# A change to a kernel

A Trainium2 kernel in Tile. Each change is traced through the code before it is run; then its result is given, and at the end why.

## The inputs

From the reference program:

~~~python
D_MODEL = 1024
BATCH = 1
SEQ = 512
DEPTH = 1
CHUNK = 64
D_MIX = D_MODEL
HEAD_DIM = 64
ATT_WIDTH = 3 * D_MIX // 8
ATT_HEADS = ATT_WIDTH // HEAD_DIM
ATT_PAST_CHUNKS = 8
ATT_BAND = (ATT_PAST_CHUNKS + 1) * CHUNK
REL_CLIP = 128
ML_WIDTH = 3 * D_MIX // 8
ML_HEADS = ML_WIDTH // HEAD_DIM
CONV_WIDTH = 4
GLA_WIDTH = D_MIX - ATT_WIDTH - ML_WIDTH
GLA_HEADS = 4
GLA_DV = GLA_WIDTH // GLA_HEADS
GLA_DK = GLA_DV // 2
GLA_KW = GLA_HEADS * GLA_DK
GLA_RANK = 16
GLA_TAU = 16.0
IN_SPLITS = (ATT_WIDTH, ATT_WIDTH, ATT_WIDTH, ATT_WIDTH,
             ML_WIDTH, ML_WIDTH, ML_WIDTH, ML_WIDTH, ML_HEADS, ML_HEADS, ML_WIDTH,
             GLA_KW, GLA_KW, GLA_WIDTH, GLA_RANK, GLA_WIDTH)
D_IN = sum(IN_SPLITS)
EPS = 1e-6
NEG = -1e30
MLA_HEADS = 8
QK_NOPE_DIM = 64
QK_ROPE_DIM = 32
QK_HEAD_DIM = QK_NOPE_DIM + QK_ROPE_DIM
V_HEAD_DIM = 64
Q_LORA_RANK = 256
KV_LORA_RANK = 128
ROPE_THETA = 10000.0
Q_BLOCK = 128
MLA_OUT = MLA_HEADS * V_HEAD_DIM
RWKV_HEADS = 8
def setup_inputs(seed=0):
    out = dict(first_inputs(seed))
    for name, value in second_inputs(seed + 1).items():
        if name != "x":
            out[name + "_2"] = value
    return out
def setup_inputs(seed=0):
    import zlib
    import numpy as np
    out = dict(_drawn_inputs(seed))
    spreads = {}
    factors = {'b_alpha': 2.772,
     'rel_bias': 7.004,
     'q_norm_g_2': 3.966,
     'kv_norm_g_2': 3.301,
     'mla_out_g_2': 4.472,
     'rwkv_w2_2': 8.0,
     'rwkv_a0_2': 4.002,
     'rwkv_a2_2': 4.034,
     'rwkv_k_k_2': 8.0,
     'rwkv_k_a_2': 5.991,
     'rwkv_gn_g_2': 6.605,
     'rwkv_gn_b_2': 7.302,
     'router_b_2': 3.964,
     'exp_b1_2': 8.0,
     'exp_b2_2': 6.427,
     'ln2_g_2': 2.809,
     'ln2_b_2': 2.863}
    for name, (base, spread) in spreads.items():
        noise = np.random.default_rng([zlib.crc32(name.encode()), seed]).standard_normal(out[name].shape)
        drawn = base * np.exp(spread * noise) if base else spread * noise
        out[name] = __import__('jax').numpy.asarray(drawn.astype(out[name].dtype))
    for name, factor in factors.items():
        out[name] = (out[name] * factor).astype(out[name].dtype)
    return out
~~~

## The kernel

This version passes the check below. Parts that the changes do not touch are left out, as marked.

~~~python
import numpy as np
from contextlib import ExitStack
from types import SimpleNamespace
import concourse.bass as bass
from concourse import mybir
F32 = mybir.dt.float32
F32R = mybir.dt.float32r
I32 = mybir.dt.int32
U32 = mybir.dt.uint32
U8 = mybir.dt.uint8
AF = mybir.ActivationFunctionType
OP = mybir.AluOpType
AX = mybir.AxisListType
PSUM = bass.MemoryType.PSUM
P = 128
S = 512
# ... lines 17 to 19 left out
KD = D // P
# ... lines 21 to 25 left out
TOPK = 4
# ... lines 27 to 29 left out
PLACES = [0] + [r for pair in zip(range(17, E), range(2, 17)) for r in pair]
# ... lines 31 to 51 left out
def constants():
# ... lines 53 to 56 left out
    pairs = lambda s: ((t // s % 2 == 0) & (u // s == t // s + 1)).astype(np.float32)
    half = lambda m, s, j: m.reshape(P, 64 // s, 2, s)[:, :, j].reshape(P, 64)
    gm = [half(pairs(s), s, 1) for s in LEVELS]
# ... lines 60 to 71 left out
    for n, sz in enumerate((16, 32)):
        xy[:, 2 * n + 1] = half(pairs(sz), sz, 1)
        xy[:, 2 * n] = half(pairs(sz).T, sz, 0)
# ... lines 75 to 84 left out
    c["bd2"] = np.kron(np.eye(2), np.ones((64, 64))).astype(np.float32)
# ... lines 86 to 91 left out
class K:
    def __init__(self, tc, nc, I, ctx):
        self.tc, self.nc, self.I, self.ctx = tc, nc, I, ctx
        self.uid = 0
    def pool(self, name, bufs=1, space=None, ctx=None, side=None):
# ... lines 97 to 102 left out
    def t(self, pool, shape, dt=F32, tag=None, bufs=None):
        self.uid += 1
        kw = {}
        if tag is not None:
            kw["tag"] = tag
        if bufs is not None:
            kw["bufs"] = bufs
        return pool.tile(list(shape), dt, name=f"{tag or 't'}_{self.uid}", **kw)
    def unit(self, src, nk, n, parts=None, after=(), gain=None):
        nc = self.nc
        assert nk * n <= self.usize
        raw = self.t(self.rawp, [P, self.usize], tag="raw")
# ... lines 115 to 121 left out
        hi, lo = parts
        with ExitStack() as order:
            for ins in after:
                order.enter_context(self.tc.issue_after(ins))
# ... lines 126 to 136 left out
    def stream(self, ctx, usize, raw, hi, lo, side="right"):
# ... lines 138 to 142 left out
def setup(k, ctx):
    nc, I = k.nc, k.I
# ... lines 145 to 156 left out
    k.ones = k.t(cp, [P, P], tag="ones")
    nc.vector.memset(k.ones, 1.0)
def transpose_split(k, psp, src, nk, hi, lo, scale=None, src_tag=None):
    nc = k.nc
    for kk in range(nk):
        ps = k.t(psp, [P, S], tag="ps")
# ... lines 163 to 165 left out
def evac_split(k, ps, hi, lo, sc=None):
# ... lines 167 to 171 left out
        nc.scalar.activation(hi, ps, AF.Identity, scale=sc)
        nc.vector.scalar_tensor_tensor(out=lo, in0=ps, scalar=sc, in1=hi.bitcast(F32), op0=OP.mult, op1=OP.subtract)
def block1(k):
    nc, I, tc = k.nc, k.I, k.tc
    st = ExitStack()
    with st:
# ... lines 178 to 186 left out
        with body:
            hp = k.pool("hn1", 1, None, body)
            hh = k.t(hp, [P, KD, S], F32R, tag="hh")
            hl = k.t(hp, [P, KD, S], F32R, tag="hl")
            with k.tc.tile_pool(name="x1", bufs=1) as xp:
# ... lines 192 to 198 left out
                for _ in range(WARM):
                    nc.tensor.matmul(warm[:, :P], k.ones, k.ones, start=True, stop=True)
# ... lines 201 to 209 left out
                transpose_split(k, psp, lambda t, kk: x[:, t, kk * P:(kk + 1) * P], KD, hh, hl,
# ... lines 211 to 215 left out
            def proj_T_pieces(c0, n, evac):
                nf = n // P
                us = [k.unit(w[:, i * 4:(i + 1) * 4, c0:c0 + n], 4, n) for i in range(2)]
                pss = [k.t(mmp, [P, S], tag="mm") for _ in range(nf)]
                for i, (uh, ul) in enumerate(us):
                    for f in range(nf):
                        for j in range(4):
                            kk = i * 4 + j
                            fs = slice(f * P, (f + 1) * P)
                            k.mm3(pss[f], uh[:, j, fs], ul[:, j, fs], hh[:, kk], hl[:, kk], kk == 0, kk == KD - 1)
# ... lines 226 to 237 left out
            def proj_tok_pieces(c0, n, evac):
# ... lines 239 to 242 left out
                pss = [k.t(mmp, [P, S], tag="mm") for _ in range(NT)]
                for i, (uh, ul) in enumerate(us):
                    for t in range(NT):
                        for j in range(kc):
                            kk = i * kc + j
                            ts = slice(t * P, (t + 1) * P)
                            k.mm3(pss[t][:, :n], hh[:, kk, ts], hl[:, kk, ts], uh[:, j], ul[:, j], kk == 0, kk == KD - 1)
# ... lines 250 to 257 left out
            with ExitStack() as c2:
                more = attention_inputs(k, a, proj_T_pieces, proj_tok_pieces, ap[0])
                gla(k, proj_T, proj_tok, psp, psb, y, c2, more)
                run_all(more)
# ... lines 262 to 306 left out
        pss = [k.t(mmp, [P, S], tag="mm") for _ in range(NT)]
# ... lines 308 to 318 left out
        pss = [k.t(mmp, [P, S], tag="mm") for _ in range(NT)]
# ... lines 320 to 330 left out
    k.nc.scalar.activation(th, ps, AF.Tanh, scale=0.5)
# ... lines 332 to 342 left out
def gla(k, proj_T, proj_tok, psp, psb, y, ctx, more):
    nc, I = k.nc, k.I
# ... lines 345 to 354 left out
        raw = k.t(mp, [P, nm], tag="raw")
# ... lines 356 to 435 left out
    together([levels()], more, FILL)
# ... lines 437 to 494 left out
                nc.vector.tensor_mul(sq, sq, h3(gain))
                nc.vector.scalar_tensor_tensor(out=h3(out[:, t]), in0=h3(G[:, t]), scalar=1.0, in1=sq, op0=OP.add, op1=OP.mult)
    return apply
def mlstm(k, proj_T, proj_tok, psp, psb, y, mp, mw, more, step, early):
    nc, I = k.nc, k.I
    gctx = ExitStack()
    tp = k.pool("mlt", 1, None, gctx)
    gate = k.t(mp, [P, NT, 38], tag="gate")
    nc.gpsimd.memset(gate, 0.0)
    A = y[:, :, 384:768]
    v = k.t(mp, [P, NT, 6, 65], tag="v")
    nc.gpsimd.memset(v, 1.0)
    gg = k.t(mp, [P, 384], tag="gg")
    nc.scalar.dma_start(gg, I["rv"][0:1, RV["ml_g"]].to_broadcast([P, 384]))
    nsel = k.t(mp, [38, 6, P], F32R, tag="nsel")
    nc.vector.scalar_tensor_tensor(
        out=nsel, in0=k.ident[0:38, 0:6].unsqueeze(2).to_broadcast([38, 6, P]), scalar=-1.0,
        in1=k.ident[0:38, 32:38].unsqueeze(2).to_broadcast([38, 6, P]), op0=OP.mult, op1=OP.subtract)
    def ev_o(t, ps):
        nc.scalar.copy(gate[:, t, 0:6], ps[:, 384:390])
        nc.scalar.copy(gate[:, t, 32:38], ps[:, 390:396])
        nc.scalar.activation(A[:, t], ps[:, :384], AF.Tanh, scale=0.5)
    proj_tok(2688, 396, ev_o)
    pg = k.t(psb, [P, S], tag="ps")
    for t in range(NT):
        nc.tensor.transpose(pg[:38, t * P:(t + 1) * P], gate[:, t], k.ident)
    lf = k.t(tp, [6, S], tag="lf")
    log_sigmoid(k, tp, lf, pg[32:38], S, slice(32, 38), k.pv[32:38, PV["bf"]])
    zero = k.t(mw, [P, S], tag="Dt")[0:6]
    nc.vector.memset(zero, 0.0)
    F = k.t(tp, [6, S], tag="F")
    nc.vector.tensor_tensor_scan(out=F, data0=lf, data1=zero, initial=0.0, op0=OP.add, op1=OP.add)
    um = k.t(tp, [38, S], tag="um")
    nc.gpsimd.memset(um, 0.0)
    M = k.t(tp, [P, S], tag="ls_a")[0:38]
    nc.gpsimd.memset(M, 0.0)
    nc.vector.scalar_tensor_tensor(out=um[0:6], in0=pg[0:6], scalar=k.pv[0:6, PV["bi"]], in1=F, op0=OP.add, op1=OP.subtract)
    nc.vector.tensor_tensor_scan(out=M[0:6], data0=um[0:6], data1=um[0:6], initial=0.0, op0=OP.max, op1=OP.max)
    nc.vector.tensor_add(um[32:38], F, M[0:6])
    Mr = k.t(mp, [38, S], F32R, tag="M")
    nc.vector.tensor_copy(Mr, M)
    nc.vector.tensor_sub(Mr[32:38], M[0:6], Mr[0:6])
    pu = k.t(psb, [P, S], tag="ps")
    for t in range(NT):
        nc.tensor.transpose(pu[:, t * 38:(t + 1) * 38], um[:, t * P:(t + 1) * P], k.ident[:38, :38])
    uT = k.t(mp, [P, NT, 38], tag="uT")
    nc.vector.tensor_copy(uT, pu[:, :NT * 38].rearrange("p (t n) -> p t n", t=NT))
    em = k.t(mp, [P, NT, 6], tag="em")
    nc.scalar.activation(em, uT[:, :, 32:38], AF.Exp, scale=-1.0)
    gctx.close()
    cw = k.t(mp, [P, 24], tag="cw")
    nc.vector.tensor_scalar_mul(cw, k.pv[:, PV["conv"]], 0.5)
    qk = k.t(mp, [P, 6, S], tag="qk")
    def conv(f0):
        def ev(f, ps):
            f = f0 + f
            c = k.t(mw, [P, S], tag="cv")
            th = k.t(mw, [P, S], tag="Dt")
            nc.scalar.activation(c, ps, AF.Identity, scale=cw[:, f * 4 + 3:f * 4 + 4])
            for j in (2, 1, 0):
                d = 3 - j
                nc.vector.scalar_tensor_tensor(out=c[:, d:], in0=ps[:, :S - d], scalar=cw[:, f * 4 + j:f * 4 + j + 1],
                                               in1=c[:, d:], op0=OP.mult, op1=OP.add)
            nc.scalar.activation(th, c, AF.Tanh)
            nc.vector.scalar_tensor_tensor(out=qk[:, f], in0=th, scalar=1.0, in1=c, op0=OP.add, op1=OP.mult)
        return ev
    for i in range(3):
        proj_T(1536 + 256 * i, 256, conv(2 * i))
    def ev_v(t, ps):
        nc.scalar.copy(v[:, t, :, 0:64], ps[:, :384].rearrange("p (h d) -> p h d", h=6))
    proj_tok(2304, 384, ev_v)
    num = k.t(mp, [P, NT, 6, 65], tag="num")
    pctx = ExitStack()
    pp = k.pool("mlp", 1, None, pctx)
    def pair(m):
        hh = (2 * m, 2 * m + 1)
        pm = []
        for h in hh:
            pm.append(k.t(psp, [P, S], tag="ps"))
            nc.tensor.matmul(pm[-1], nsel[:, h], Mr, start=True, stop=True)
# ... lines 575 to 581 stand in the diff
                                        base=0, channel_multiplier=-1)
            pss = [k.t(p_, [P, S], tag="ps") for p_ in (psp, psb)]
            for a, ps in enumerate(pss):
# ... lines 585 to 591 stand in the diff
                yield
        for a, h in enumerate(hh):
            po = k.t(psp, [P, S], tag="ps")
            for i in range(NT):
                for j in range(i + 1):
                    nc.tensor.matmul(po[:, i * 65:(i + 1) * 65], sd[a][j][:, (i - j) * P:(i - j + 1) * P], v[:, j, h],
                                     start=j == 0, stop=j == i)
# ... lines 599 to 608 stand in the diff
    nc.vector.scalar_tensor_tensor(out=rden, in0=num[:, :, :, 64], scalar=-1.0, in1=num[:, :, :, 64], op0=OP.mult, op1=OP.max)
    nc.vector.tensor_max(rden, rden, em)
    nc.vector.reciprocal(rden, rden)
    nc.vector.tensor_scalar_mul(gg, gg, 0.25)
    norm = head_norm(k, mw, num[:, :, :, 0:64], rden.rearrange("p t h -> p (t h)"), A, A, 6, gg)
    early(3084, 384)
    norm()
    def ev_g(t, ps):
        B = k.t(mw, [P, S], tag="cv")[:, :384]
        silu2(k, mw, B, ps[:, :384], 384, "Dt")
        nc.vector.tensor_mul(A[:, t], A[:, t], B)
    proj_tok(3084, 384, ev_g)
def attention_inputs(k, a, proj_T_pieces, proj_tok_pieces, ap):
    nc, I = k.nc, k.I
    qk = a.qk = k.t(ap, [P, 6, S], tag="qk")
    v = a.v = k.t(ap, [P, NT, 384], tag="v")
    bias = a.bias = k.t(ap, [P, 6, S], tag="bias")
    nc.scalar.dma_start(bias, I["relx"])
    for h in range(6):
        nc.gpsimd.memset(bias[0:64, h, S - 64:], NEG)
    def ev(f0):
        def e(f, ps):
            if f0 + f < 3:
                nc.scalar.mul(qk[:, f0 + f], ps, 0.125)
            else:
                nc.scalar.copy(qk[:, f0 + f], ps)
        return e
    for i in range(3):
        yield from proj_T_pieces(256 * i, 256, ev(2 * i))
    def ev_v(t, ps):
        nc.scalar.copy(v[:, t], ps[:, :384])
    yield from proj_tok_pieces(768, 384, ev_v)
def attention(k, a, psp, y, aw, step):
    nc = k.nc
    qk, v, bias = a.qk, a.v, a.bias
    def scores(i, m):
        pss = [k.t(psp, [P, S], tag="ps") for _ in range(2)]
        for a, ps in enumerate(pss):
            hs = slice(a * 64, a * 64 + 64)
            nc.tensor.matmul(ps[:, :(i + 1) * P], qk[hs, m, i * P:(i + 1) * P], qk[hs, 3 + m, :(i + 1) * P], start=True, stop=True)
        return pss
    def head(i, h, st):
        if h == 0:
            st.sums = k.t(aw, [P, 6], tag="sums")
        def out():
            if h == 0:
                st.po = k.t(psp, [P, S], tag="ps")
            return st.po[:, h * 64:(h + 1) * 64]
        if h % 2 == 0:
            st.ps = scores(i, h // 2)
        yield from softmax_pv(k, aw, psp, None, None, bias[:, h], lambda j: v[:, j, h * 64:(h + 1) * 64], out,
                              st.sums[:, h:h + 1], i, 1.0, st.ps[h % 2])
        if h % 2:
            step()
        if h == 5:
            nc.vector.reciprocal(st.sums, st.sums)
            nc.vector.tensor_mul(y[:, i, 0:384].rearrange("p (h d) -> p h d", h=6),
                                 st.po[:, :384].rearrange("p (h d) -> p h d", h=6),
                                 st.sums.unsqueeze(2).to_broadcast([P, 6, 64]))
    for i in range(NT):
        st = SimpleNamespace()
        for h in range(6):
            run_all(head(i, h, st))
def attention_gate(k, proj_tok_pieces, y, aw):
    nc = k.nc
    def ev_g(t, ps):
        g = k.t(aw, [P, S], tag="s")[:, :384]
        silu2(k, aw, g, ps[:, :384], 384, "pT")
        o = y[:, t, 0:384]
        nc.vector.scalar_tensor_tensor(out=o, in0=o, scalar=0.5, in1=g, op0=OP.mult, op1=OP.mult)
    return proj_tok_pieces(1152, 384, ev_g)
def softmax_pv(k, pool, psp, qT, kT, bias, v, out, total, i, scale, ps=None):
    nc = k.nc
    L = (i + 1) * P
    if ps is None:
        ps = k.t(psp, [P, S], tag="ps")
        nc.tensor.matmul(ps[:, :L], qT, kT[:, :L], start=True, stop=True)
    s = k.t(pool, [P, S], tag="s")
    mx = k.t(pool, [P, 1], tag="mx")
    nc.vector.tensor_tensor_reduce(out=s[:, :L], in0=ps[:, :L], in1=bias[:, S - L:], scale=1.0, scalar=-3.0e38,
                                   op0=OP.add, op1=OP.max, accum_out=mx)
    nc.vector.tensor_scalar_mul(mx, mx, -scale)
    nc.scalar.activation(s[:, :L], s[:, :L], AF.Exp, bias=mx, scale=scale, accum_out=total)
    yield
    pt = k.t(psp, [P, S], tag="ps")
    for j in range(i + 1):
        nc.tensor.transpose(pt[:, j * P:(j + 1) * P], s[:, j * P:(j + 1) * P], k.ident)
    pT = k.t(pool, [P, S], tag="pT")
    nc.any.tensor_copy(pT[:, :L], pt[:, :L])
    yield
    out = out()
    for j in range(i + 1):
        nc.tensor.matmul(out, pT[:, j * P:(j + 1) * P], v(j), start=j == 0, stop=j == i)
def staggered(gens):
    cur = None
    for g in gens:
        next(g)
        yield
        if cur is not None:
            yield from cur
        cur = g
    yield from cur
def together(gens, fill=None, rate=0.0):
    gens = list(gens)
    due = 0.0
    while gens:
        n = len(gens)
        for g in list(gens):
            if next(g, gens) is gens:
                gens.remove(g)
            due += rate / n
            while due >= 1.0:
                next(fill, None)
                due -= 1.0
def run_all(gen):
    for _ in gen:
        pass
def summed(k, ps, group):
    for i, (o, a, b) in enumerate(group):
        k.nc.tensor.matmul(ps[:, o], a, b, start=i == 0, stop=i == len(group) - 1)
def bcast(k, pool, name, tag, n=None, off=0, bufs=None, eng=None):
    sl = RV[name]
    n = n or sl.stop - sl.start
    t = k.t(pool, [P, n], tag=tag, bufs=bufs)
    (eng or k.nc.scalar).dma_start(t, k.I["rv"][0:1, sl.start + off:sl.start + off + n].to_broadcast([P, n]))
    return t
I1, I2 = 2, 3
# ... lines 736 to 742 stand in the diff
MAGIC = 12582912.0
def rope_tables(k, psp):
    nc, I = k.nc, k.I
    k.cosn = k.t(k.cp, [P, NT, 16], tag="cosn")
    k.sinn = k.t(k.cp, [P, NT, 16], tag="sinn")
    k.cst = k.t(k.cp, [P, S], tag="cst")
    with ExitStack() as st:
        p = k.pool("rope", 1, None, st)
        pi = k.t(p, [P, NT], I32, tag="pi")
        nc.scalar.dma_start(pi, I["pos"])
        invf = k.t(p, [P, 16], tag="invf")
        nc.scalar.dma_start(invf, I["invf"])
        pf = k.t(p, [P, NT], tag="pf")
        nc.vector.tensor_copy(pf, pi)
        ang = k.t(p, [P, NT, 16], tag="ang")
        n = k.t(p, [P, NT, 16], tag="n")
        half = k.t(p, [P, 1], tag="half")
        nc.vector.memset(half, float(np.pi / 2))
        nc.vector.tensor_mul(ang, pf.unsqueeze(2).to_broadcast([P, NT, 16]), invf.unsqueeze(1).to_broadcast([P, NT, 16]))
        nc.vector.tensor_scalar(out=n, in0=ang, scalar1=float(1 / (2 * np.pi)), scalar2=MAGIC, op0=OP.mult, op1=OP.add)
        nc.vector.tensor_scalar_add(n, n, -MAGIC)
        for c in (C1, C2, C3):
            nc.vector.scalar_tensor_tensor(out=ang, in0=n, scalar=-c, in1=ang, op0=OP.mult, op1=OP.add)
        nc.vector.tensor_scalar(out=ang, in0=ang, scalar1=3.1415925, scalar2=-3.1415925, op0=OP.min, op1=OP.max)
        nc.scalar.activation(k.sinn, ang, AF.Sin)
        nc.vector.scalar_tensor_tensor(out=n, in0=ang, scalar=-1.0, in1=ang, op0=OP.mult, op1=OP.max)
        nc.scalar.activation(k.cosn, n, AF.Sin, scale=-1.0, bias=half)
        cs = k.t(p, [P, NT, 2, 16, 2], tag="cs")
        for j in range(2):
            nc.vector.tensor_copy(cs[:, :, 0, :, j], k.cosn)
            nc.vector.tensor_scalar_mul(cs[:, :, 1, :, j], k.sinn, 1.0 if j else -1.0)
        ps = k.t(psp, [P, S], tag="ps")
        for t in range(NT):
            nc.tensor.transpose(ps[:64, t * P:(t + 1) * P], cs[:, t].rearrange("p a b c -> p (a b c)"), k.ident)
        nc.vector.tensor_copy(k.cst[64:128], ps[:64])
class Mod:
    def __init__(self, k, pool, psp):
        self.k, self.pool, self.psp = k, pool, psp
        nc = k.nc
        c = k.pv[:, PV["c"]]
        self.act = k.t(pool, [P, 8], tag="cact", bufs=1)
        nc.scalar.activation(self.act, c, AF.Tanh, scale=0.5)
        nc.vector.scalar_tensor_tensor(out=self.act, in0=self.act, scalar=1.0, in1=c, op0=OP.add, op1=OP.mult)
        nc.vector.tensor_scalar_mul(self.act, self.act, 0.5)
        self.acc = None
        self.cols = k.t(pool, [P, 4, KD], tag="cols", bufs=1)
        self.todo = [(v, kk) for v in range(6) for kk in range(KD)]
        self.raw = []
        self.wait = 13
    def load(self):
        k = self.k
        n = 6 * KD - len(self.todo) + len(self.raw)
        if n == 6 * KD:
            return
        v, kk = divmod(n, KD)
        self.raw.append(k.t(self.pool, [P, D], tag="mraw"))
        k.nc.sync.dma_start(self.raw[-1], k.I["ada_w"][kk * P:(kk + 1) * P, v * D:(v + 1) * D])
    def step(self):
        self.wait -= 1
        if self.wait > 0:
            return
        if self.wait == 0:
            for _ in range(2):
                self.load()
        elif self.todo:
            self.piece(*self.todo.pop(0))
            self.load()
    def finish(self):
        while self.todo:
            self.step()
    def piece(self, v, kk):
        k = self.k
        nc = k.nc
        raw = self.raw.pop(0)
        if kk == 0:
            self.acc = k.t(self.pool, [P, D], tag="acc", bufs=1)
            nc.vector.tensor_scalar_mul(self.acc, raw, self.act[:, 0:1])
        else:
            nc.vector.scalar_tensor_tensor(out=self.acc, in0=raw, scalar=self.act[:, kk:kk + 1], in1=self.acc,
                                           op0=OP.mult, op1=OP.add)
        if kk < KD - 1:
            return
        ps = k.t(self.psp, [P, S], tag="ps")
        for j in range(KD):
            nc.tensor.matmul(ps[:, j:j + 1], self.acc[:, j * P:(j + 1) * P], k.ones[:, 0:1], start=True, stop=True)
# ... lines 828 to 846 left out
    raw = k.t(pool, [P, D], tag="mraw")
# ... lines 848 to 881 left out
class Block2:
    def __init__(self, k):
        self.k = k
        self.hctx = ExitStack()
        hp = k.pool("h2", 1, None, self.hctx, "right")
        self.hh = k.t(hp, [P, KD, S], F32R, tag="hh")
        self.hl = k.t(hp, [P, KD, S], F32R, tag="hl")
# ... lines 889 to 905 left out
    def inputs(self, t, x, pool, psp):
# ... lines 907 to 915 left out
        for i in range(2):
# ... lines 917 to 930 left out
            nc.scalar.copy(self.hh[:, ks, ts], h)
            nc.vector.tensor_sub(self.hl[:, ks, ts], h, self.hh[:, ks, ts])
    def run(self, stream, ctx, tail):
# ... lines 934 to 936 left out
        with ExitStack() as st:
            self.rwkv_setup(st)
            lat = self.lp = k.pool("mlat", 1, None, st)
            with ExitStack() as s0:
# ... lines 941 to 946 left out
                for f in range(4):
                    together([self.quarter(f), self.projections(f + 1) if f < 3 else self.mla_lat(lat)] + sub)
# ... lines 949 to 953 left out
            with ExitStack() as s1:
# ... lines 955 to 964 left out
                with ExitStack() as s2:
                    self.mp = k.pool("rwi", 4, None, s2)
                    together([self.invert(0), self.invert(1)] + sub, mla, RATES[0])
                    together([self.invert(2), self.invert(3)], mla, RATES[1])
                with ExitStack() as s2:
                    self.mp = k.pool("rwm", 4, None, s2)
                    together([self.chain(f) for f in range(4)], mla, RATES[2])
# ... lines 972 to 1000 left out
    def proj_T(self, *c0):
# ... lines 1002 to 1004 left out
        pss = [k.t(self.mmp, [P, S], tag="mm") for _ in c0]
        for s in (slice(0, S // 2), slice(S // 2, S)):
            for ps, (uh, ul) in zip(pss, us):
                for kk in range(KD):
                    k.mm3(ps[:, s], uh[:, kk], ul[:, kk], self.hh[:, kk, s], self.hl[:, kk, s], kk == 0, kk == KD - 1)
        return pss
    def projections(self, f, pk=None):
# ... lines 1012 to 1014 left out
        for n, (c, i) in enumerate(((512, 4), (0, 0), (1024, 8))):
            ps = pk
            if n or pk is None:
# ... lines 1018 to 1020 left out
                for kk in range(KD):
                    k.mm3(ps, uh[:, kk], ul[:, kk], self.hh[:, kk], self.hl[:, kk], kk == 0, kk == KD - 1)
# ... lines 1023 to 1029 left out
        nc, I = k.nc, k.I
# ... lines 1031 to 1058 left out
    def quarter(self, f):
        k = self.k
        q = self.q[f]
        yield from self.feature(f, q.km, q.rm)
        yield from self.removal(q)
    def mixed(self, f, ps, out):
        k = self.k
        k.nc.scalar.activation(out, ps, AF.Identity, scale=self.c["om"][:, f:f + 1])
# ... lines 1067 to 1093 left out
    def feature(self, f, km, rm):
# ... lines 1095 to 1125 left out
        for t in range(NT):
            nc.vector.tensor_tensor_scan(out=cs[:, t, 1:], data0=th[:, t * P:(t + 1) * P], data1=k.ones, initial=0.0,
# ... lines 1128 to 1166 left out
        ps = k.t(self.psp, [P, S], tag="ps")
# ... lines 1168 to 1170 left out
    def removal(self, q):
        k = self.k
        nc, c = k.nc, self.c
        pss = [k.t(self.psp, [P, S], tag="ps") for _ in range(2)]
# ... lines 1175 to 1179 left out
        for a, ps in enumerate(pss):
# ... lines 1181 to 1189 left out
    def substitute(self, qs):
# ... lines 1191 to 1202 left out
        for _ in range(3):
# ... lines 1204 to 1253 left out
        lo, hi = slice(0, 64), slice(64, 128)
# ... lines 1255 to 1260 left out
        py = ps_of()
# ... lines 1262 to 1265 left out
    def chain(self, f):
# ... lines 1267 to 1280 left out
        for t in range(NT):
            mo = k.t(mp, [P, 2, 3, P], tag="mo")
            pss = [ps_of() for _ in range(2)]
# ... lines 1284 to 1376 left out
    def mla_lat(self, lp):
        k = self.k
        nc, I = k.nc, k.I
# ... lines 1380 to 1382 left out
        for ch in range(2):
            cs = slice(ch * 208, (ch + 1) * 208)
            us = [k.unit(w[:, i * 4:(i + 1) * 4, cs], 4, 208) for i in range(2)]
            pss = [k.t(self.mmp, [P, S], tag="mm") for _ in range(2)]
            for i, (uh, ul) in enumerate(us):
                for t in range(NT):
                    o = pss[t // 2][:, (t % 2) * 208:(t % 2 + 1) * 208]
                    yield
                    for j in range(4):
                        kk = i * 4 + j
                        ts = slice(t * P, (t + 1) * P)
                        k.mm3(o, self.hh[:, kk, ts], self.hl[:, kk, ts], uh[:, j], ul[:, j],
# ... lines 1395 to 1409 left out
        nc, I = k.nc, k.I
# ... lines 1411 to 1431 left out
        ps = k.t(self.psp, [P, S], tag="ps")
# ... lines 1433 to 1445 left out
        nc, I = k.nc, k.I
# ... lines 1447 to 1450 left out
        ps = k.t(self.psp, [P, S], tag="ps")
# ... lines 1452 to 1464 left out
    def mla_attend(self):
# ... lines 1466 to 1470 left out
        def head(g, i, h, st):
# ... lines 1472 to 1476 left out
            hh = 2 * g + h
# ... lines 1478 to 1481 left out
            yield from softmax_pv(k, aw, self.psp, st.qT[:, h, i * P:(i + 1) * P], st.kT[:, h], self.tri,
                                  lambda j: self.v[:, j, hh * 64:(hh + 1) * 64], out, sums[:, h:h + 1], i,
# ... lines 1484 to 1498 left out
        sts = [SimpleNamespace(sums=[None] * NT) for _ in range(4)]
        yield from staggered([head(g, i, h, sts[g]) for g in range(4) for i in range(NT) for h in range(2)])
        yield from self.mla_out()
    def mla_out(self):
        k = self.k
        nc, ap = k.nc, self.ap
        hi = k.t(ap, [P, 3, S], F32R, tag="qh")
# ... lines 1506 to 1518 left out
        def units(k0, nh, parts):
            return [k.unit(wo[:, k0 + kk:k0 + kk + 1, nh * S:(nh + 1) * S], 1, S, pp and [a.unsqueeze(1) for a in pp],
                           gain=buf[:, nh:nh + 1] if k0 else None)
                    for kk, pp in enumerate(parts)]
# ... lines 1523 to 1542 left out
        hi = k.t(ap, [P, 3, S], F32R, tag="qh")
# ... lines 1544 to 1552 left out
class Tail:
# ... lines 1554 to 1586 left out
    def mix_out(self, b):
# ... lines 1588 to 1591 left out
        with ExitStack() as st:
# ... lines 1593 to 1615 left out
            rs = [SimpleNamespace() for _ in range(NT)]
            routes = []
            done = []
            for i in range(n + 4):
# ... lines 1620 to 1622 left out
                with tc.issue_after(done[-1][1]):
# ... lines 1624 to 1631 left out
            self.after = self.slots(pw, [0], self.first)
    def router(self, psp):
        k = self.k
        nc, I, p = k.nc, k.I, self.mp
        self.rw = k.t(p, [P, KD, E], tag="rws")
        ps = k.t(psp, [P, S], tag="ps")
        with ExitStack() as st:
# ... lines 1639 to 1641 left out
            for kk in range(KD):
                nc.tensor.matmul(ps[:, :E], k.ones, self.rw[:, kk], start=kk == 0, stop=kk == KD - 1)
# ... lines 1644 to 1666 left out
    def route(self, t, rt, pool):
# ... lines 1668 to 1686 left out
        pp = k.t(self.psp, [P, S], tag="ps")
        nc.tensor.matmul(pp[:, :E], k.ones, r.before[:, t], start=True, stop=False)
        nc.tensor.matmul(pp[:, :E], r.strict, r.mask[:, t], start=False, stop=True)
        nc.vector.scalar_tensor_tensor(out=r.pm[:, t], in0=pp[:, :E], scalar=1.0, in1=r.mask[:, t], op0=OP.add, op1=OP.mult)
# ... lines 1691 to 1696 left out
        nc.scalar.copy(r.pos[:, t], pp[:, :E])
# ... lines 1698 to 1727 left out
        r.before = k.t(pool, [P, NT, E], tag="before")
# ... lines 1729 to 1732 left out
        r.slot = k.t(pool, [P, 2], tag="slot")
# ... lines 1734 to 1751 left out
    def slots(self, pool, es, ps=None):
# ... lines 1753 to 1772 left out
        ps = k.t(self.psp, [P, S], tag="ps")
# ... lines 1774 to 1780 left out
    def places_of(self, pool):
# ... lines 1782 to 1787 left out
        nc.tensor.matmul(pc[:, W], k.ones, tot, start=True, stop=True)
# ... lines 1789 to 1792 left out
        more = k.t(pool, [E, E], tag="more")
        self.rank = k.t(pool, [E, 1], tag="rank")
        nc.vector.scalar_tensor_tensor(out=key, in0=self.cnt[W], scalar=float(E), in1=self.places[W, 2], op0=OP.mult, op1=OP.add)
        nc.vector.tensor_mul(more, key, k.ident[W, W])
        nc.vector.tensor_reduce(out=own, in_=more, axis=AX.X, op=OP.add)
        nc.vector.tensor_scalar(out=more, in0=key, scalar1=own, scalar2=None, op0=OP.is_gt)
        nc.vector.tensor_reduce(out=self.rank, in_=more, axis=AX.X, op=OP.add)
        self.takes = k.t(pool, [P, E], tag="takes")
        nc.gpsimd.memset(self.takes, 0.0)
        nc.vector.tensor_scalar(out=self.takes[W], in0=self.places[W, 0], scalar1=self.rank, scalar2=None, op0=OP.is_equal)
        po = k.t(self.psp, [P, S], tag="ps")
        nc.tensor.matmul(po[0:1, W], r.slot[W, 1:2], self.takes[W], start=True, stop=True)
        self.order = k.t(pool, [1, E], I32, tag="order")
        nc.vector.tensor_scalar_mul(self.order, po[0:1, W], -1.0)
        self.gT = k.t(pool, [E, S], tag="gT")
        mT = k.t(pool, [E, S], tag="mT")
        for src, dst in ((r.ge, self.gT), (r.pm, mT)):
            pg = k.t(self.psp, [P, S], tag="ps")
            for t in range(NT):
                nc.tensor.transpose(pg[W, t * P:(t + 1) * P], src[:, t], k.ident)
            nc.scalar.copy(dst, pg[W])
        pp = k.t(self.psp, [P, S], tag="ps")
        for i, src in enumerate((self.gT, mT)):
            for t in range(NT):
                c = (i * NT + t) * E
                nc.tensor.matmul(pp[:, c:c + E], src[:, t * P:(t + 1) * P], self.takes[W], start=True, stop=True)
        p4 = pp[:, :2 * NT * E].rearrange("p (i t e) -> p i t e", i=2, t=NT)
        nc.vector.tensor_scalar_mul(r.val[:, :, :, 2], p4[:, 0], 0.5)
        nc.vector.tensor_copy(r.pm, p4[:, 1])
    def rest(self, pool):
        k = self.k
        nc = k.nc
        W = slice(0, E)
        tmp = k.t(pool, [E, E], tag="more")
        held = k.t(pool, [E, 1], tag="own")
        nc.vector.tensor_mul(tmp, self.takes[W], self.places[W, 1])
        nc.vector.tensor_reduce(out=held, in_=tmp, axis=AX.X, op=OP.add)
        ps = k.t(self.psp, [P, S], tag="ps")
        nc.tensor.matmul(ps[:, W], held.to_broadcast([E, P]), k.ident[W, W], start=True, stop=True)
        self.held = k.t(pool, [P, E], tag="held")
        nc.vector.tensor_copy(self.held, ps[:, W])
        over = k.t(pool, [P, E + 1], tag="over")
        nc.vector.tensor_sub(over[:, W], self.cnt, self.held)
        nc.vector.tensor_scalar_max(over[:, W], over[:, W], 0.0)
        nc.vector.tensor_reduce(out=over[:, E:], in_=over[:, W], axis=AX.X, op=OP.max)
        self.over = k.t(pool, [P, E + 1], I32, tag="overi")
        nc.vector.tensor_copy(self.over, over)
    def make_lists(self, pool):
        k, r = self.k, self.r
        nc, tc = k.nc, k.tc
        pad = k.t(pool, [P, NT, E, 2], I32, tag="pad")
        nc.gpsimd.memset(pad, 0)
        nc.gpsimd.iota(pad[:, :, :, 0], [[0, NT * E]], base=S, channel_multiplier=1)
        nc.sync.dma_start(self.lists.rearrange("(b p e) two -> p b (e two)", p=P, e=E),
                          pad.rearrange("p b e two -> p b (e two)"))
        pairs = k.t(pool, [P, NT, TOPK, 2], I32, tag="pairs")
        nc.gpsimd.iota(pairs[:, :, :, 0], [[P, NT], [0, TOPK]], base=0, channel_multiplier=1)
        nc.vector.tensor_scalar_mul(pairs[:, :, :, 1].bitcast(F32), r.g, 0.5)
        pk = k.t(pool, [P, NT, TOPK], tag="pk")
        dest = k.t(pool, [P, NT, TOPK], I32, tag="dest")
        for t in range(NT):
            tmp = k.t(pool, [P, TOPK, E], tag="tmp")
            nc.vector.tensor_sub(r.pos[:, t], r.pos[:, t], self.held)
            nc.vector.tensor_mul(tmp, self.one_hot(t, pool), r.pos[:, t].unsqueeze(1).to_broadcast([P, TOPK, E]))
            nc.vector.tensor_reduce(out=pk[:, t], in_=tmp, axis=AX.X, op=OP.add)
        far = k.t(pool, [P, NT, TOPK], tag="far")
        nc.vector.tensor_scalar(out=far, in0=pk, scalar1=0.0, scalar2=2.0 ** 20, op0=OP.is_lt, op1=OP.mult)
        nc.vector.scalar_tensor_tensor(out=pk, in0=pk, scalar=float(E), in1=r.idf, op0=OP.mult, op1=OP.add)
        nc.vector.tensor_add(dest, pk, far)
        scat = []
        for t in range(NT):
            for j in range(TOPK):
                s = nc.gpsimd.indirect_dma_start(
                    out=self.lists, out_offset=bass.IndirectOffsetOnAxis(ap=dest[:, t, j:j + 1], axis=0),
                    in_=pairs[:, t, j], in_offset=None, bounds_check=S * E - 1, oob_is_err=False)
                for o in scat:
                    tc.declare_no_dep(s.ins, o.ins, reason="each place of the lists is written once")
                scat.append(s)
    def experts(self, ctx):
        k = self.k
        nc, I, tc = k.nc, k.I, k.tc
        self.prev = None
        self.mw = mw = k.pool("moew", 2, None, ctx, "right")
        xg = [k.t(mw, [P, D], tag="xg") for _ in range(2)]
        for x in xg:
            nc.vector.memset(x, 0.0)
# ... lines 1879 to 1884 stand in the diff
        self.gt2 = k.t(self.late, [P, 256], tag="gt2q")
        for n in range(4):
            v = MR["gt2"]
            nc.scalar.dma_start(self.gt2[n * 32:(n + 1) * 32], k.modr[v:v + 1, n * 256:(n + 1) * 256].to_broadcast([32, 256]))
        xg = self.gather(self.idx[:, 1:2])
        before = None
        for j in range(E):
            if j == 0:
                e, takes = 0, k.ident[:, 0:1]
            else:
                e = nc.values_load(self.order[0:1, j:j + 1], engines=[mybir.EngineType.SP], min_val=0, max_val=E - 1)
                takes = self.takes[:, j:j + 1]
            nxt = SimpleNamespace(nb=BLOCKS[j], rows=self.rows[:, j], gate=self.gate[:, j])
            one, nxt.two = self.weight(e)
            then = {}
            if j % 2 == 0 and j + 2 < E:
                then[0] = lambda: self.slots(mw, [j + 2, j + 3])
            if before is not None and before.uT is None:
                then[2] = lambda: self.turn_u(before)
            if j + 1 < E:
                def following():
                    nonlocal x, xg
                    x = self.turned(xg)
                    if j + 2 < E:
                        xg = self.gather(self.idx[:, j + 2:j + 3])
                if j:
                    then[4] = following
            self.up(nxt, x, takes, one, then)
            if before is not None:
                self.down(before)
            if j == 0:
                self.turn_u(nxt)
                self.down(nxt)
                following()
                nxt = None
            before = nxt
            with tc.issue_after(self.sc):
                if j in (2, 10):
                    self.last_rows(j // 8)
                if j == E - 1:
                    self.final_rows()
            if j in LB:
                with tc.issue_after(self.sc):
                    self.last_bias(*divmod(LB.index(j), NT))
        self.turn_u(before)
        self.down(before)
        self.rest(self.late)
        most = nc.values_load(self.over[0:1, E:E + 1], min_val=0, max_val=S)
        with tc.If(most > 0):
            self.make_lists(mw)
            with tc.For_i(0, E, 1) as e:
                n = nc.values_load(self.over[0:1, bass.ds(e, 1)], min_val=0, max_val=S)
                with tc.If(n > 0):
                    self.more(e, 0)
                    for blk in range(1, NT):
                        with tc.If(n > P * blk):
                            self.more(e, blk)
    def more(self, e, blk):
        k = self.k
        nc = k.nc
        self.prev = None
        slots = k.t(self.mw, [P, 2], I32, tag="slots")
        nc.sync.dma_start(slots, self.lists.rearrange("(b p e) two -> b p e two", p=P, e=E)[blk, :, bass.ds(e, 1)]
                          .rearrange("p a two -> p (a two)"))
        takes = k.t(self.mw, [P, 1], tag="pickb")
        nc.vector.tensor_copy(takes, k.ident[:, bass.ds(e, 1)])
        f = k.t(self.mw, [P, 1, 2], tag="f1")
        nc.vector.tensor_copy(f[:, :, 0], slots[:, 0:1])
        nc.vector.tensor_copy(f[:, :, 1], slots[:, 1:2].bitcast(F32))
        rows, gate = (k.t(self.mw, [P, 1, 4], dt, tag=n) for dt, n in ((I32, "rowsb"), (F32, "gateb")))
        self.spread_rows(f, 1, rows, gate)
        x = self.turned(self.gather(slots[:, 0:1]))
        one, two = self.weight(e)
        st = SimpleNamespace(nb=4, rows=rows[:, 0], gate=gate[:, 0], two=two)
        self.up(st, x, takes, one, {})
        self.turn_u(st)
        self.down(st)
    def gather(self, slots):
        k = self.k
        xg = k.t(self.mw, [P, D], tag="xg")
# ... lines 1965 to 1968 left out
    def turned(self, xg):
        k = self.k
        col = lambda a, kk: k.modc[:, a, kk:kk + 1]
        x = k.t(self.mw, [P, KD, P], tag="x")
# ... lines 1973 to 1984 left out
    def up(self, st, x, takes, units, then):
        k = self.k
        nc, tc = k.nc, k.tc
        mw = self.mw
        mm = nc.tensor.matmul
        ps = [k.t(self.hp, [P, S], tag="h") for _ in range(st.nb)]
        with ExitStack() as order:
            if self.prev is not None:
                order.enter_context(tc.issue_after(self.prev))
            for i in range(KD):
# ... lines 1995 to 2001 left out
                if i == KD - 2:
# ... lines 2003 to 2005 left out
                    bias = k.t(mw, [P, S], tag="bias")
# ... lines 2007 to 2010 left out
    def swiglu(self, ps, bias):
        k = self.k
        nc = k.nc
        mw = self.mw
        h = k.t(mw, [P, S], tag="h")
        nc.vector.tensor_add(h, ps, bias)
        pv = h.rearrange("p (n two) -> p n two", two=2)
        g = k.t(mw, [P, 256], tag="sg")
        l = k.t(mw, [P, 256], tag="sl")
        th = k.t(mw, [P, 256], tag="sth")
        u = k.t(mw, [P, 256], tag="u", bufs=4)
# ... lines 2022 to 2027 left out
    def turn_u(self, st):
        k = self.k
        st.uT = []
        for b0 in range(0, st.nb, 2):
# ... lines 2032 to 2035 left out
            uT = k.t(self.mw, [P, 4, P], tag="uT")
            st.uT += [uT[:, 0:2], uT[:, 2:4]][:n]
            k.nc.scalar.copy(uT[:, :2 * n], ps[:, :2 * n * P].rearrange("p (a n) -> p a n", a=2 * n))
    def down(self, st):
# ... lines 2040 to 2042 left out
        ps = [k.t(self.yp, [P, S], tag="y") for _ in range((st.nb + 1) // 2)]
        of = lambda b: ps[b // 2][:, b % 2 * 256:(b % 2 + 1) * 256]
        with tc.issue_after(self.prev):
# ... lines 2046 to 2056 left out
        for b in range(st.nb):
            y = k.t(self.mw, [P, 256], tag="y", bufs=4)
# ... lines 2059 to 2065 left out
    def last_rows(self, n):
        k = self.k
        ns = slice(n * S, (n + 1) * S)
        rows = k.t(self.mw, [P, 4, S], tag="rows", bufs=1)
# ... lines 2070 to 2074 left out
    def last_bias(self, n, t):
# ... lines 2076 to 2081 left out
        ps = k.t(self.psp, [P, S], tag="ps")
        nc.tensor.matmul(ps, self.gT[:, t * P:(t + 1) * P], b2, start=True, stop=True)
        z = k.t(self.mw, [P, S], tag="lbz", bufs=1)
        nc.vector.tensor_mul(z, ps, gt)
        nc.gpsimd.tensor_add(x, x, z)
    def final_rows(self):
        k = self.k
        rows = k.t(self.mw, [P, 2, D], tag="rows", bufs=1)
# ... lines 2090 to 2092 left out
    def final(self, out):
# ... lines 2094 to 2100 left out
        tiny = k.t(self.mw, [P, NT, 4], tag="tiny", bufs=1)
# ... lines 2102 to 2117 left out
def tail(k, t, out):
    with ExitStack() as ctx:
        t.hp = k.pool("mmh", 4, PSUM, ctx)
# ... lines 2121 to 2190 left out
def kernel(**inputs):
    import concourse.bacc as bacc
    import concourse.tile as tile
    from concourse.bass_utils import run_bass_kernel_spmd
    nc = bacc.Bacc("TRN2", target_bir_lowering=False, num_devices=1)
    arrays = {"in_" + n: a for n, a in host(inputs).items()}
    I = {n[3:]: nc.dram_tensor(n, a.shape, mybir.dt.from_np(a.dtype), kind="ExternalInput").ap() for n, a in arrays.items()}
# ... lines 2198 to 2202 left out
~~~

## The check

Each version is built for the chip and then run in the instruction-level simulator with its race detector on. The run must end, and the outputs must be finite and agree with the reference within bounds. A version can fail by a data race, a semaphore race, a deadlock, NaN or inf, wrong values, a read of memory that it has not written, or a refusal by the build. The simulator fills memory that was never written with NaN and refuses most reads of bytes that still belong to an earlier tile. Tile gives a tile its slot at its first write; tiles of one tag take their slots in the order in which the code first writes them, while other ready work may be reordered; a deadlock over slots is found when the kernel is built.

## Change 1, to the kernel above

~~~diff
--- before.py
+++ after.py
@@ -575,7 +575,7 @@
         sd = [[], []]
         for j in range(NT):
             n = S - j * P
-            Dt = [k.t(pp, [P, S], tag="Dp", bufs=2) for _ in hh]
+            Dt = [k.t(mw, [P, S], tag=tag) for tag in ("Dt", "cv")]
             for a, h in enumerate(hh):
                 nc.scalar.activation(Dt[a][:, :n], pm[a][:, j * P:], AF.Exp, bias=uT[:, j, h:h + 1])
                 nc.gpsimd.affine_select(out=Dt[a][:, :P], in_=Dt[a][:, :P], pattern=[[1, P]], compare_op=OP.is_ge, fill=0.0,
@@ -585,7 +585,7 @@
                 hs = slice(a * 64, a * 64 + 64)
                 nc.tensor.matmul(ps[:, :n], qk[hs, 3 + m, j * P:(j + 1) * P], qk[hs, m, j * P:], start=True, stop=True)
             for a, ps in enumerate(pss):
-                s = k.t(pp, [P, n], tag=f"sd{j}", bufs=3)
+                s = k.t(pp, [P, n], tag=f"sd{j}", bufs=4)
                 nc.vector.scalar_tensor_tensor(out=s[:, :n], in0=ps[:, :n], scalar=0.125, in1=Dt[a][:, :n], op0=OP.mult, op1=OP.mult)
                 sd[a].append(s)
             if j % 2:
@@ -599,10 +599,7 @@
             nc.scalar.copy(num[:, :, h], po[:, :NT * 65].rearrange("p (t d) -> p t d", t=NT))
             step()
             yield
-    def pairs():
-        for m in range(3):
-            yield from pair(m)
-    together([pairs()], more, MORE)
+    together([staggered([pair(m) for m in range(3)])], more, MORE)
     pctx.close()
     run_all(more)
     rden = k.t(mp, [P, NT, 6], tag="rden")
@@ -736,7 +733,7 @@
 LB = (4, 5, 6, 7, 12, 13, 14, 15)
 FILL = 1.0
 WARM = 56
-MORE = 1.0
+MORE = 1.3
 RATES = (1.8, 1.8, 2.7)
 C1, C2 = 6.28125, float(np.float32(2 * np.pi - 6.28125))
 C3 = float(2 * np.pi - 6.28125 - np.float64(np.float32(2 * np.pi - 6.28125)))
@@ -1879,6 +1876,10 @@
         xg = self.gather(self.idx[:, 0:1])
         self.pre += [self.load(self.weight(0)[1](i)) for i in range(EARLY - KD, 4)]
         self.biases(ctx)
+        idle = k.t(self.hp, [P, S], tag="h")
+        with tc.issue_after(self.after):
+            for _ in range(WARM // 2):
+                nc.tensor.matmul(idle[:, :P], k.ones, k.ones, start=True, stop=True)
         x = self.turned(xg)
         self.places_of(self.late)
         self.slots(mw, [1])
~~~

### Trace

1. The diff, hunk by hunk.
   - Hunk 1: `Dt` moves from pool `pp`, tag "Dp", two buffers, to one tile of `mw` tag "Dt" and one of tag "cv", both [P, S] fp32.
   - Hunk 2: `sd{j}` in `pp` goes from 3 to 4 buffers, with widths n = 512, 384, 256 and 128.
   - Hunk 3: the serial `pairs()` becomes `staggered([pair(0), pair(1), pair(2)])`. This changes the order of writes to `psp` "ps", `psb` "ps", "Dt", "cv" and `sd{j}`.
   - Hunk 4: `MORE` goes from 1.0 to 1.3, so `more` is pulled more often.
   - Hunk 5: a tile `idle` of tag "h" in `hp`, written by 28 matmuls of `k.ones` under `issue_after(self.after)`.

2. Hunk 1, the operands. `for tag in ("Dt", "cv")` gives `Dt[0]` tag "Dt" and `Dt[1]` tag "cv". Both are SBUF tiles of the shape that `conv` already gives those tags. The activation writes `[:, :n]`, `affine_select` rewrites `[:, :P]` in SBUF on GpSimd, and the vector instruction reads `[:, :n]`. Every byte read is written first, since n is at least 128. The earlier users of the tags (`zero`, `c`, `th`) have had their last access in code before this loop. The count of buffers in `mw` is not printed.

3. Hunk 2, space and lifetime. One more set of `sd` costs (512+384+256+128)*4 = 5120 bytes per partition. Removing "Dp" gives back 2*2048 = 4096, so the growth is 1024 bytes, which is small. On lifetimes: pair 0 writes two `sd0` and two `sd1`, then pair 1 writes two of each before pair 0 is consumed, so four are live. Pair 2 comes after pair 0's `po` matmuls in the code. Four buffers cover that.

4. Hunk 3, the order of code. `pair` yields at `if j % 2:` (after j = 1 and j = 3) and after each head's `po`. In `staggered`, the first trip is `next(pair 0)`: j = 0, 1. The second trip is `next(pair 1)`: its two `pm` and j = 0, 1; only then does `yield from cur` run pair 0 through j = 2, 3 and both `po`. The third trip is `next(pair 2)`: two `pm` and j = 0, 1, then the rest of pair 1. The closing `yield from cur` ends pair 2.

5. First writes of `psp` tag "ps" from these lines, in order:
   - pair 0: pm0a, pm0b, score j=0, score j=1
   - pair 1: pm1a, pm1b, score j=0, score j=1
   - pair 0: score j=2, score j=3, po, po

   The second score tile of each j comes from `psb`. `pm` is read at every j by `nc.scalar.activation(Dt[a][:, :n], pm[a][:, j * P:], AF.Exp, ...)`, so pm0a and pm0b stay live until pair 0's j = 3, which is now written after pair 1's start. Does `psp` have enough slots for both `pm` pairs plus a score tile, five in all?

6. The pool lines are left out, so the count has to be bounded. The Trainium skill's PSUM page gives 8 banks per partition, 2 KiB each; a [P, S] fp32 tile is 512*4 = 2048 bytes, one bank. `proj_tok_pieces`, still run by `more` here, takes `pss = [k.t(mmp, ...) for _ in range(NT)]` with NT = 4 and goes over units outside and t inside, with `start` at kk = 0 and `stop` at kk = 7. With more than one unit, all four accumulators are open together. `proj_T_pieces` already cuts 8*256 into two units of 1024 columns, so a single unit of 8*384 = 3072 for this projection would be much larger than that; several units are the natural reading. So `mmp` needs 4 banks and `psb` at least 1, leaving `psp` at most 3. The old serial pair needs exactly 3: two `pm` and one score tile. The figures agree.

7. Run with three slots. pm0a and pm0b take two; pair 0's score j=0 and then j=1 use the third, released by the vector read. pm1a takes that third slot. pm1b then needs pm0a or pm0b released. pm0b's last read is pair 0's j = 3 activation into a "cv" tile, and pm0a's is the one into a "Dt" tile.

8. Can pair 0's j = 2 and 3 activations go ahead of pm1b? For a = 1, "cv" tiles are first written in code order: pair 0 j=0, j=1, pair 1 j=0, j=1, then pair 0 j=2, j=3. Pair 1's j=0 "cv" write reads pm1b, which is not written. So pair 0's j=2 "cv" tile gets no slot, whatever the number of buffers in `mw`, and pm0b is not released. For a = 0, pair 1's first "Dt" can be written from pm1a, but its j=0 score tile is behind pm1b in "ps". Even if `mw` held enough "Dt" slots for pair 0's j = 2 and 3 reads of pm0a to happen early, pm1b would get pm0a's slot and the three would be pm0b, pm1a, pm1b.

9. That last branch continues: pm1b written, the next "ps" tile, pair 1's score j=0, needs pm0b free. pm0b needs "cv" tiles for pair 0's j = 2, 3, behind pair 1's two, which are held until pair 1's score tiles of a = 1 arrive from `psb`. With four "cv" buffers that could untangle; with two it cannot. Four "Dt" and four "cv" would be 8 tiles of 2 KiB in `mw`, and those tags have served only as short-lived temporaries. With the usual one or two buffers, pair 1's j=0 "Dt" waits for a score tile that waits for pm0, and pair 0's "Dt" waits behind it: a closed ring. Step 8 was therefore too strong about "whatever the number"; the ring needs three `psp` slots and fewer than four "Dt".

10. Would four `psp` slots help? Then pm0a, pm0b, pm1a and pm1b fill all four, pair 1's score j=0 waits for pm0, and pair 0's j=2 and 3 "Dt" tiles wait behind pair 1's unconsumed ones. With two "Dt" buffers the same ring closes.

11. Hunk 4: `next(fill, None)` tolerates an exhausted `more`, and `run_all(more)` finishes whatever is left. A rate alone removes no wait.

12. Hunk 5: `idle` writes 128 columns of one bank, each matmul with `start=True`, and nothing reads it. `hp` has 4 buffers; `idle` has no later accessor than its own matmuls, so the `up` tiles can take its slot. `k.ones` is set by `memset` at setup. `self.after` is assigned in `mix_out`; its type is in left-out lines.

13. Weighing. Operands, space and `sd` lifetimes close. The fault met first is a circular wait over slots in PSUM tag "ps" and SBUF tags "Dt" and "cv": pair 1 opens while pair 0 still holds both `pm` banks, and pair 0's releasing reads stand behind pair 1's tiles. The scheduler would find this at build. It rests on unprinted buffer counts, bounded by the eight banks and the four "mm" accumulators. The forecast is a deadlock.

Verdict before the run: it deadlocks (chance of passing: 12 in 100).

### Result

The version deadlocked.

~~~text
DeadlockException: Deadlock detected!
Tile ps_498_2450 (needed by I-2451, InstMatmult from kernel.py::574) is waiting for a slot of tag 'ps' of pool 'ps1' (bufs=3); all of that tag's slots are held by ps_467_2382, ps_468_2384, ps_497_2448.
Tile Dt_511_2486 (needed by I-2488, InstActivation from kernel.py::580) is waiting for a slot of tag 'Dt' of pool 'mlw' (bufs=2); all of that tag's slots are held by Dt_499_2452, Dt_505_2466.
Tile ps_508_2473 (needed by I-2475, InstMatmult from kernel.py::586) is waiting for a slot of tag 'ps' of pool 'psb1' (bufs=1); all of that tag's slots are held by ps_502_2459.
Tile hi_649_3151 (needed by I-3153, InstTensorCopy from kernel.py::126) is waiting for a slot of tag 'hi' of pool 'hi10' (bufs=3); all of that tag's slots are held by hi_630_3039, hi_633_3045, hi_644_3107.
Tile raw_655_3225 (needed by I-3226, InstDMACopy from kernel.py::116) is waiting for a slot of tag 'raw' of pool 'raw10' (bufs=3); all of that tag's slots are held by raw_648_3149, raw_653_3217, raw_654_3221.
If the tiles on a line above must be live at the same time, raise bufs= for their tag or give some of them another tag.
  line 2200, in kernel: with tile.TileContext(nc) as tc:
~~~

## Trying a fix

Step 9 found it: `psp` has three slots, held by pm0a, pm0b (ps_467, ps_468) and pm1a (ps_497), so pm1b (ps_498) waits; Dt_511 waits behind Dt_499 and Dt_505. The first yield must come after j = 3, when `pm` is dead.

~~~diff
--- before.py
+++ after.py
@@ -589,5 +589,5 @@
                 nc.vector.scalar_tensor_tensor(out=s[:, :n], in0=ps[:, :n], scalar=0.125, in1=Dt[a][:, :n], op0=OP.mult, op1=OP.mult)
                 sd[a].append(s)
-            if j % 2:
+            if j == NT - 1:
                 yield
         for a, h in enumerate(hh):
~~~

Pair m+1 now opens after pair m's last `pm` read, so two `pm` and one score tile fit three `psp` slots, and "Dt" and "cv" are consumed within each j. Every `sd{j}` tag holds exactly four tiles before pair m's `po` matmuls. `step()` runs with no `pm` live. Fewer yields shift the filling work to `run_all(more)`. The 1024 extra bytes and the `idle` matmuls remain unproved risks, judged smaller. Chance of passing: 85 in 100.

The patched version passed the check.

The run confirms that the ring is gone and that `idle`, the extra bytes and `MORE` at 1.3 build together; no hunk was tested alone, and the patched version was not run on a chip. The patch cures the fault. It gives up opening a pair before j = 2 and 3 of the last, and one yield per pair. "must come after j = 3" is too strong: a `staggered` that advances each pair twice first would serve. "Every `sd{j}` tag holds exactly four tiles" fails for pair 2, which has two.

## Why change 1 failed

The rule comes from the section on the check: tiles of one tag are first written in the order of the code, so the build deadlocks when the read that releases a slot needs a tile whose own slot comes only after earlier tiles of its tag are written or released, and that in turn needs the slot the read would release. The old serial `pairs()` protected these lines: all four j of a pair, and so the last reads of its `pm`, stood before the next pair's first tile.

On a chip. The build stops while the instructions are being ordered, so no program exists and nothing reaches a chip.

The trace in hindsight. Steps 5, 7 and 8 decided it: five live tiles against `psp`, then pair 0's activations behind pair 1's temporaries.

Step 9 is false where the "cv" tiles are "held until pair 1's score tiles of a = 1 arrive from `psb`": for j = 0 that tile is ps_502, which already holds its slot. In that branch the a = 1 product stands behind the a = 0 product in tag `sd0`, which needs the `psp` score tile. The ring stands. Step 9 is also false in its closing condition, that the ring "needs three `psp` slots and fewer than four "Dt"": step 10 closes the same ring with four slots, and by step 9's own branch two "cv" buffers block it even with four "Dt".

Step 6 inferred "`psp` at most 3" and step 9 "one or two buffers" without the pool lines, which are left out; the message gives 3 for `ps1`, 1 for `psb1` and 2 for `Dt`. The 5120, 4096 and 1024 bytes recount correctly. Step 10's four slots are not run. The passing run of the patched version showed no second fault.

To carry over. When a serial loop of generators is staggered, list at each yield the tiles still awaiting a read, and check whether the releasing reads need tiles whose tag the next generator has already queued for.
